# A change to a kernel

A Trainium2 kernel in raw Bass. Each change is traced through the code before it is run; then its result is given, and at the end why.

## The inputs

From the reference program:

~~~python
D_MODEL = 1024
BATCH = 1
SEQ = 256
DEPTH = 1
DEC_BATCH = 8
DEC_SEQ = 16
PAST_LEN = 512
CHUNK = 64
D_CONV_A = D_MODEL
D_CONV_B = D_MODEL
K_A = 3
K_B = 31
N_GROUPS = 4
EXPERTS_PER_GROUP = 8
N_EXPERTS = N_GROUPS * EXPERTS_PER_GROUP
TOP_K_IN_GROUP = 2
D_EXPERT = D_MODEL // 2
RMS_EPS = 1e-6
LN_EPS = 1e-5
SPLITS = (D_CONV_A, 2 * D_CONV_A, 3 * D_CONV_A, 3 * D_CONV_A + D_CONV_B, 3 * D_CONV_A + 2 * D_CONV_B)
IN_COLS = 3 * D_CONV_A + 2 * D_CONV_B + 2 * D_MODEL
kernel_name = "hybrid_shortconv_conformer_hmoe_stream_step"
_drawn_inputs = setup_inputs
def setup_inputs(seed: int = 0) -> dict:
    key = jax.random.key(seed)
    ks = jax.random.split(key, 32)
    f32 = jnp.float32
    nrm = lambda k, shape, s: jax.random.normal(k, shape, f32) * s
    L = DEPTH
    return {
        "x_prompt": nrm(ks[0], (BATCH, SEQ, D_MODEL), 1.0),
        "x_sample": nrm(ks[1], (DEC_BATCH, DEC_SEQ, D_MODEL), 1.0),
        "cache_conv_a": nrm(ks[2], (L, DEC_BATCH, K_A - 1, D_CONV_A), 1.0),
        "cache_conv_b": nrm(ks[3], (L, DEC_BATCH, K_B - 1, D_CONV_B), 1.0),
        "norm1_g": 1.0 + nrm(ks[4], (L, D_MODEL), 0.02),
        "w_in": nrm(ks[5], (L, D_MODEL, IN_COLS), D_MODEL ** -0.5),
        "gate_b": nrm(ks[6], (L, 2 * D_MODEL), 0.02),
        "conv_a_w": nrm(ks[7], (L, K_A, D_CONV_A), K_A ** -0.5),
        "w_out_a": nrm(ks[8], (L, D_CONV_A, D_MODEL), D_CONV_A ** -0.5),
        "conv_b_w": nrm(ks[9], (L, K_B, D_CONV_B), K_B ** -0.5),
        "conv_b_b": nrm(ks[10], (L, D_CONV_B), 0.02),
        "ln_b_g": 1.0 + nrm(ks[11], (L, D_CONV_B), 0.02),
        "ln_b_b": nrm(ks[12], (L, D_CONV_B), 0.02),
        "w_out_b": nrm(ks[13], (L, D_CONV_B, D_MODEL), D_CONV_B ** -0.5),
        "b_out_b": nrm(ks[14], (L, D_MODEL), 0.02),
        "w_o": nrm(ks[15], (L, D_MODEL, D_MODEL), D_MODEL ** -0.5),
        "norm2_g": 1.0 + nrm(ks[16], (L, D_MODEL), 0.02),
        "router_group_w": nrm(ks[17], (L, D_MODEL, N_GROUPS), D_MODEL ** -0.5),
        "router_group_b": nrm(ks[18], (L, N_GROUPS), 0.01),
        "router_expert_w": nrm(ks[19], (L, D_MODEL, N_EXPERTS), D_MODEL ** -0.5),
        "router_expert_b": nrm(ks[20], (L, N_EXPERTS), 0.01),
        "exp_w_gate": nrm(ks[21], (L, N_EXPERTS, D_MODEL, D_EXPERT), D_MODEL ** -0.5),
        "exp_w_up": nrm(ks[22], (L, N_EXPERTS, D_MODEL, D_EXPERT), D_MODEL ** -0.5),
        "exp_w_down": nrm(ks[23], (L, N_EXPERTS, D_EXPERT, D_MODEL), D_EXPERT ** -0.5),
        "final_norm_g": 1.0 + nrm(ks[24], (D_MODEL,), 0.02),
    }
def setup_inputs(seed=0):
    import zlib
    import numpy as np
    out = dict(_drawn_inputs(seed))
    spreads = {}
    factors = {'gate_b': 4.36,
     'ln_b_g': 10.735,
     'ln_b_b': 4.188,
     'b_out_b': 3.543,
     'router_group_b': 14.795,
     'router_expert_b': 11.376,
     'final_norm_g': 8.146,
     'norm2_g': 2.94}
    for name, (base, spread) in spreads.items():
        noise = np.random.default_rng([zlib.crc32(name.encode()), seed]).standard_normal(out[name].shape)
        drawn = base * np.exp(spread * noise) if base else spread * noise
        out[name] = __import__('jax').numpy.asarray(drawn.astype(out[name].dtype))
    for name, factor in factors.items():
        out[name] = (out[name] * factor).astype(out[name].dtype)
    return out
~~~

## The kernel

This version passes the check below. Parts that the changes do not touch are left out, as marked.

~~~python
from contextlib import ExitStack
import concourse.bass as bass
from concourse import mybir
F32 = mybir.dt.float32
F32R = mybir.dt.float32r
I32 = mybir.dt.int32
U32 = mybir.dt.uint32
BF16 = mybir.dt.bfloat16
ALU = mybir.AluOpType
ACT = mybir.ActivationFunctionType
AX = mybir.AxisListType
P = 128
def trunk_program(nc, x_prompt, x_sample, cache_a, cache_b, norm1_g, w_in, gate_b, conv_a_w, w_out_a, conv_b_w,
                  conv_b_b, ln_b_g, ln_b_b, w_out_b, b_out_b, w_o, norm2_g, group_w, group_b, expert_w, expert_b,
                  w_gate, w_up, w_down, final_g, y_prompt, y_sample, new_a_prompt, new_a_sample, new_b_prompt,
                  new_b_sample):
    D = x_prompt.shape[2]
    NP = x_prompt.shape[1]
    NS, TS = x_sample.shape[0], x_sample.shape[1]
    N = NP + NS * TS
    NT = N // P
    KB = D // P
    KA_TAPS, KB_TAPS = conv_a_w.shape[1], conv_b_w.shape[1]
    HA, HB = KA_TAPS - 1, KB_TAPS - 1
    NE, DE = w_gate.shape[1], w_gate.shape[3]
    NG = group_w.shape[2]
    EPG = NE // NG
    HK = DE // P
    T = 64
    TQ = T // 2
    QE = DE // 2
    HALF = 512
    RING = 6
    MAX_ITEMS = NE + 2 * N // T
    R = NG + NE
    BIG = 1.0e30
    PA = HA + NP
    SA = HA + TS
    PB, SB = HB + NP, HB + TS
    WA, WB = PA + NS * SA, PB + NS * SB
    SECTION = {"B": 0, "C": 1, "H": 2, "GA": 3, "GB": 4, "gA": 5, "gB": 6}
    CHUNKS = [("GB", 0), ("GA", 0), ("GB", 1), ("GA", 1), ("C", 0), ("H", 0), ("C", 1), ("H", 1), ("B", 0),
              ("B", 1), ("Wa", 0), ("Wa", 1), ("gA", 0), ("gA", 1), ("gB", 0), ("gB", 1), ("Wb", 0), ("Wb", 1),
              ("Wo", 0), ("Wo", 1)]
    NCH = len(CHUNKS)
    GROUPS = []
# ... lines 47 to 49 left out
    UNITS = 2 * NCH
    UK = KB // 2
    NW = 3
    BY_ACT = ("GB", "C", "Wa", "gA", "gB")
    CHUNK_END = [1 + max(i for i, x in enumerate(GROUPS) if x[2] == q) for q in range(NCH)]
    NBANK = 4
    def group(s, m):
        return [i for i, x in enumerate(GROUPS) if x[0] == s and x[1] == m][0]
    AUX = [("vec", 0, "dve")]
# ... lines 59 to 61 left out
    OUT_TILES = ["ap", "as", "bp", "bs0", "bs1"]
    AUX += [("new", j, "act") for j in range(2 * len(OUT_TILES))]
    AUX += [("mean", 0, "dve"), ("var", 0, "dve")]
    AUX += [("x2T", j, "act" if j % 2 else "dve") for j in range(2 * NT)]
    AUX += [("logit", i, "dve") for i in range(NT)]
    AUX += [("pos", 0, "dve"), ("table", 0, "dve"), ("quarters", 0, "dve")]
    AUX += [("spread", j, "act") for j in range(4)]
    HEAD = 6
    PRODUCTS = {q: [] for q in range(NCH)}
# ... lines 71 to 77 left out
    NPS = 4
    SLICES = {2: 4, 3: 5, 4: 4, 5: 5, 6: 4, 7: 5, 8: 4, 9: 5, 10: 5, 11: 5, 12: 5, 13: 5}
    MEAN_AT, VAR_AT, NEW_AT = 13, 14, 9
    def aux(name, j=0):
        return AUX.index([a for a in AUX if a[0] == name and a[1] == j][0])
    V_N1, V_GATE, V_CA, V_CB = 0, 1, 3, 3 + KA_TAPS
    V_CBB = V_CB + KB_TAPS
    V_LNG, V_LNB, V_BO, V_N2 = V_CBB + 1, V_CBB + 2, V_CBB + 3, V_CBB + 4
    NV = V_N2 + 1
    with ExitStack() as ctx:
        def sb(name, shape, dt=F32):
            return ctx.enter_context(nc.sbuf_tensor(name, shape, dt))
        def sem(name):
            return ctx.enter_context(nc.semaphore(name))
        bank = [ctx.enter_context(nc.psum_tensor(f"bank{i}", [P, 512], F32)) for i in range(8)]
# ... lines 93 to 96 left out
        def at(name, shape, dt, offset):
            return nc.alloc_sbuf_tensor_at(name, shape, dt, offset=offset)
        UNIT = 4 * UK * HALF
        ACTS = 4 * KB * N
# ... lines 101 to 110 left out
        cva_lo = at("cva_lo", [P, KB, N], F32R, same_at + ACTS)
        cvb = at("cvb", [P, KB, N], F32, same_at + 2 * ACTS)
        cvb_lo = at("cvb_lo", [P, KB, N], F32R, same_at + 2 * ACTS)
        n_tok = at("n_tok", [P, NT, D], F32, same_at + 3 * ACTS)
# ... lines 115 to 120 left out
        ua = sb("ua", [P, KB * WA])
# ... lines 122 to 129 left out
        ident = sb("ident", [P, P])
        ones = sb("ones", [P, P])
        ones_b = sb("ones_b", [P, P], BF16)
        before_b = sb("before_b", [P, P], BF16)
# ... lines 134 to 147 left out
        def ua_new(m, tap):
            s = ua_k[:, m, PA:WA].rearrange("p (s n) -> p s n", s=NS)
            return ua_k[:, m, tap:tap + NP], s[:, :, tap:tap + TS]
        def ub_new(m, tap):
            s = ub_k[:, m, PB:WB].rearrange("p (s n) -> p s n", s=NS)
            return ub_k[:, m, tap:tap + NP], s[:, :, tap:tap + TS]
        def both(t):
            return t[:, 0:NP], t[:, NP:N].rearrange("p (s n) -> p s n", s=NS)
        sq = ua[:, 0:KB * N].rearrange("p (k n) -> p k n", k=KB)
        gf = ub[:, D:2 * D]
        junk = ub[:, 2 * D:3 * D]
        rw = ub[:, 3 * D:3 * D + KB * R].rearrange("p (k r) -> p k r", k=KB)
        ua_b, cva_b = ua[:, :].bitcast(BF16), cva[:, :, :].rearrange("p k n -> p (k n)").bitcast(BF16)
        parts = [x.rearrange("p (i d) -> p i d", d=D) for x in
                 (ua_b[:, 0:NT * D], ua_b[:, NT * D:2 * NT * D], cva_b[:, 0:NT * D])]
        pick = cvb[:, 0, 0:NT * T // 2].bitcast(BF16).rearrange("p (i t) -> p i t", i=NT)
        xe = cvb[:, 1:3, :].rearrange("p k n -> p (k n)")[:, 0:KB * T].rearrange("p (k t) -> p k t", k=KB)
        sig = cvb[:, 3:5, :].rearrange("p k n -> p (k n)")[T:2 * T, 0:DE]
        hid = cvb[:, 5:7, :].rearrange("p k n -> p (k n)")[0:T, 0:DE]
        hidT = cvb[:, 7, 0:HK * T].rearrange("p (k t) -> p k t", k=HK)
        diagonal = x2T[:, 0:4, :]
        spread_rows = x2T[:, 4:8, :]
        at_slot = cva[:, 5:7, :]
        rt = tmp[:, :, :].rearrange("p k n -> p (k n)")
        cols = [0]
        def scratch(n, rows=P):
            a = rt[0:rows, cols[0]:cols[0] + n]
            cols[0] += n
            return a
        x_in = sem("x_in")
        vec_in = sem("vec_in")
        cache_in = sem("cache_in")
        rw_in = sem("rw_in")
        rw_scaled = sem("rw_scaled")
        rstd_ready = sem("rstd_ready")
        g_in = sem("g_in")
        unit_in = [sem(f"unit_in{i}") for i in range(NW)]
        hi_ready = sem("hi_ready")
        lo_ready = sem("lo_ready")
        half_done = sem("half_done")
        x_hi_ready = sem("x_hi_ready")
        conv_first = sem("conv_first")
        product_ready = sem("product_ready")
        product_added = sem("product_added")
        in_hi_ready = sem("in_hi_ready")
        in_lo_ready = sem("in_lo_ready")
        v_done = sem("v_done")
        added = sem("added")
        merged_hi_ready = sem("merged_hi_ready")
        merged_lo_ready = sem("merged_lo_ready")
        weights_in = [[sem(f"weights_in{i}_{h}") for h in range(2)] for i in range(RING)]
        consts = sem("consts")
        zero_ready = sem("zero_ready")
        hist_zero = sem("hist_zero")
        ssq_ready = sem("ssq_ready")
        root_in = sem("root_in")
        root_out = sem("root_out")
        normed = sem("normed")
        grp_done = sem("grp_done")
        act_grp = sem("act_grp")
        dve_grp = sem("dve_grp")
        aux_done = sem("aux_done")
        act_aux = sem("act_aux")
        dve_aux = sem("dve_aux")
        conv_b_ops = sem("conv_b_ops")
        conv_a_ops = sem("conv_a_ops")
        dve_chain = sem("dve_chain")
        centred = sem("centred")
        squared = sem("squared")
        scaled = sem("scaled")
        gate_a_merged = sem("gate_a_merged")
        stage_out = [sem(f"stage_out{i}") for i in range(2)]
        tails_ready = sem("tails_ready")
        masks_ready = sem("masks_ready")
        exp_in = sem("exp_in")
        exp_out = sem("exp_out")
        counts_ready = sem("counts_ready")
        tables_ready = sem("tables_ready")
        picked = sem("picked")
        pick_half = sem("pick_half")
        rem_ready = sem("rem_ready")
        gathered = sem("gathered")
        xe_ready = sem("xe_ready")
        gate_up_clear = sem("gate_up_clear")
        gate_up_half = sem("gate_up_half")
        gate_up_done = sem("gate_up_done")
        hid_turned = sem("hid_turned")
        hidT_ready = sem("hidT_ready")
        part_ready = [sem(f"part{i}_ready") for i in range(3)]
        rest_ready = sem("rest_ready")
        sig_ready = sem("sig_ready")
        hid_ready = sem("hid_ready")
        down_half = sem("down_half")
        down_done = sem("down_done")
        y_ready = sem("y_ready")
        slots_ready = sem("slots_ready")
        coefs_ready = sem("coefs_ready")
        diagonal_ready = sem("diagonal_ready")
        own_slot_ready = sem("own_slot_ready")
        back_part = sem("back_part")
        coef_half = sem("coef_half")
        slot_coef_ready = sem("slot_coef_ready")
        y_hi_ready = sem("y_hi_ready")
        back_ready = sem("back_ready")
        combined = sem("combined")
        tile_added = sem("tile_added")
        y_out = sem("y_out")
        def wait_group_read(eng, g):
            by_act = GROUPS[g][0] in BY_ACT
            n = sum((x[0] in BY_ACT) == by_act for x in GROUPS[:g + 1])
            eng.wait_ge(act_grp if by_act else dve_grp, n)
        def wait_aux_read(eng, a):
            n = sum(x[2] == AUX[a][2] for x in AUX[:a + 1])
            eng.wait_ge(act_aux if AUX[a][2] == "act" else dve_aux, n)
        def wait_unit_used(eng, u):
            if u % 2:
                eng.wait_ge(grp_done, CHUNK_END[u // 2])
            else:
                eng.wait_ge(half_done, u // 2 + 1)
        def product_number(kind, m, tap):
            order = [x for q in range(NCH) for x in PRODUCTS[q]]
            return order.index((kind, m, tap)) + 1
# ... lines 270 to 275 left out
        def wide(slot):
            return ring[slot][:, :].rearrange("p (k c) -> p k c", k=KB)
        def deep(slot):
            return ring[slot][:, :].rearrange("p (k c) -> p k c", k=HK)
# ... lines 280 to 303 left out
        OUT_ROWS = [HA, NS * HA, HB, NS // 2 * HB, NS // 2 * HB]
        nbs = new_b_sample.rearrange("l s h d -> (l s h) d")
        OUT_DST = [new_a_prompt.rearrange("l b h d -> (l b h) d"), new_a_sample.rearrange("l s h d -> (l s h) d"),
                   new_b_prompt.rearrange("l b h d -> (l b h) d"), nbs[0:NS // 2 * HB, :], nbs[NS // 2 * HB:, :]]
        OWN_FIRST = 3 + P // TQ
        PRODUCT_COUNT = sum(len(x) for x in PRODUCTS.values())
        CONV_B_OPS = KB * (2 * KB_TAPS - HEAD)
        ACT_AUX_NEW = sum(x[2] == "act" for x in AUX[:aux("mean")])
        WO_LAST = [[i for i, x in enumerate(GROUPS) if x == ("Wo", t, NCH - 1)][0] for t in range(NT)]
        XE = bank[0][:, 0:KB * T]
        HT = bank[2][:, 0:HK * T]
        Y = bank[3]
        def gate_and_up(second):
            return bank[1 + second][:, second * QE:(second + 1) * QE]
        def back(t):
            return bank[4 + 2 * (t % 2)], bank[5 + 2 * (t % 2)]
        block = ctx.enter_context(nc.Block())
        @block.sync
        def _(sp):
# ... lines 323 to 332 left out
            def expert_weights(e, par, first):
                for c, h in ((0, 0), (1, 0), (0, 1), (1, 1), (2, 0), (2, 1)):
# ... lines 335 to 345 left out
                    sp.dma_start(dst[:, blocks, :], src[e, :, blocks, :] if first else
                                 src[bass.ds(e, 1), :, blocks, :].rearrange("e p k c -> p (e k) c"))\
                      .then_inc(weights_in[slot][h], 16)
            expert_weights(0, 0, True)
            expert_weights(1, 1, True)
            sp.wait_ge(tables_ready, 3)
            with sp.Fori(1, NE // 2) as pair:
# ... lines 353 to 356 left out
        def _(pool):
            pool.memset(zero[:], 0.0).then_inc(zero_ready, 1)
            pool.memset(ident[:], 0.0).then_inc(consts, 1)
            pool.memset(ones[:], 1.0).then_inc(consts, 1)
            pool.memset(ones_b[:], 1.0).then_inc(consts, 1)
            pool.wait_ge(consts, 3)
            pool.iota(own_slot[:], pattern=[[0, 3]], base=0, channel_multiplier=1,
                      allow_small_or_imprecise_dtypes=True).then_inc(consts, 1)
            pool.affine_select(out=ident[:], in_=ident[:], pattern=[[1, P]], compare_op=ALU.not_equal, fill=1.0,
                               base=0, channel_multiplier=-1).then_inc(consts, 1)
            pool.affine_select(out=before_b[:], in_=ones_b[:], pattern=[[1, P]], compare_op=ALU.is_gt, fill=0.0,
                               base=0, channel_multiplier=-1).then_inc(consts, 1)
            pool.iota(iota[:], pattern=[[1, T]], base=0, channel_multiplier=0,
                      allow_small_or_imprecise_dtypes=True).then_inc(consts, 1)
            pool.iota(down_rank, pattern=[[-1, NE]], base=NE, channel_multiplier=0,
                      allow_small_or_imprecise_dtypes=True).then_inc(consts, 1)
            pool.iota(pairs_before.rearrange("a (p s) -> a p s", s=2), pattern=[[1, NE // 2 + 1], [1, 2]], base=0,
                      channel_multiplier=0, allow_small_or_imprecise_dtypes=True).then_inc(consts, 1)
            pool.iota(steps[:], pattern=[[TQ, N // TQ - 1]], base=TQ, channel_multiplier=0,
                      allow_small_or_imprecise_dtypes=True).then_inc(consts, 1)
            pool.wait_ge(consts, 10)
            for dst, src in ((table_sums[:, 0:NE], ident[0:NE, 0:NE]),
                             (table_sums[:, NE:2 * NE], before_b[0:NE, 0:NE]),
                             (table_sums[:, 2 * NE:], ones[0:NE, 0:1])):
                pool.tensor_copy(dst, src).then_inc(consts, 1)
            pool.memset(ua_k[:, :, 0:HA], 0.0).then_inc(hist_zero, 1)
            pool.memset(ub_k[:, :, 0:HB], 0.0).then_inc(hist_zero, 1)
            def low_part(u):
                pool.wait_ge(hi_ready, u + 1)
                if u >= NW:
                    wait_unit_used(pool, u - NW)
                pool.tensor_tensor(w_lo[u % NW][:, :, :], raw[u % NW][:, :, :], w_hi[u % NW][:, :, :].bitcast(F32),
                                   ALU.subtract).then_inc(lo_ready, 1)
            low_part(0)
            low_part(1)
            for q, (s, half) in enumerate(CHUNKS):
# ... lines 393 to 395 left out
                for n, (kind, m, tap) in enumerate(todo):
# ... lines 397 to 400 left out
                    if tap > 1:
                        pool.wait_ge(product_added, product_number(kind, m, tap - 1))
                    cv = (cva if kind == "a" else cvb)[:, m, :]
                    pool.tensor_tensor(cv, cv, product[:, (at_n - 1) % NPS, :], ALU.add).then_inc(product_added, 1)
                if q == VAR_AT + 1:
                    for m in range(KB):
                        pool.wait_ge(in_hi_ready, KB + m + 1)
                        pool.tensor_tensor(cvb_lo[:, m, :], cvb[:, m, :], in_hi[:, m, :].bitcast(F32), ALU.subtract)\
                            .then_inc(in_lo_ready, 1)
                if 2 * q + 3 < UNITS and not todo:
# ... lines 411 to 439 left out
        def _(act):
            def load_root_table(n):
                act.activation(zero[:, n:n + 1], zero[:, 0:1], ACT.Sqrt)
# ... lines 443 to 455 left out
            def read_aux(a):
# ... lines 457 to 459 left out
                b = bank[4 + a % 4]
                act.wait_ge(aux_done, a + 1)
                if name == "cb":
                    t, mh = j // 2, j % 2
# ... lines 464 to 487 left out
            def high_part(u):
                act.wait_ge(unit_in[u % NW], 16 * (u // NW + 1))
                if u >= NW:
                    wait_unit_used(act, u - NW)
                act.activation(w_hi[u % NW][:, :, :], raw[u % NW][:, :, :], ACT.Copy).then_inc(hi_ready, 1)
            high_part(0)
            act.wait_ge(dve_aux, 1)
            for k in range(KB):
                a = aux("xT", k)
                act.wait_ge(aux_done, a + 1)
                act.activation(x_hi[:, k, :], bank[4 + a % 4][:, 0:N], ACT.Copy, scale=vec[:, k, V_N1:V_N1 + 1])\
                   .then_inc(x_hi_ready, 1)
# ... lines 500 to 505 left out
            def form_product(kind, m, tap):
                n = product_number(kind, m, tap)
                if n > NPS:
                    act.wait_ge(product_added, n - NPS)
                src, v = (ua_new, V_CA) if kind == "a" else (ub_new, V_CB)
                for x, y in zip(src(m, tap), both(product[:, (n - 1) % NPS, :])):
                    last = act.activation(y, x, ACT.Copy, scale=vec[:, m, v + tap:v + tap + 1])
                last.then_inc(product_ready, 1)
            def high_in(m, src):
                act.activation(in_hi[:, m, :], src, ACT.Copy).then_inc(in_hi_ready, 1)
            for q, (s, half) in enumerate(CHUNKS):
# ... lines 517 to 547 left out
                if q == VAR_AT:
                    for k in range(KB):
                        act.wait_ge(centred, k + 1)
                        act.activation(sq[:, k, :], cvb[:, k, :], ACT.Square).then_inc(squared, 1)
                if q == VAR_AT + 1:
                    act.wait_ge(root_in, 2)
                    act.activation(sq[:, 0, :], sq[:, 1, :], ACT.Sqrt).then_inc(root_out, 1)
                    for k in range(KB):
                        act.wait_ge(scaled, k + 1)
# ... lines 557 to 561 left out
                for g in [i for i, x in enumerate(GROUPS) if x[2] == q]:
                    m = GROUPS[g][1]
                    if q == NEW_AT and m == KB - 1:
                        act.wait_ge(product_added, PRODUCT_COUNT)
                        for a in range(aux("new", 0), aux("mean")):
                            read_aux(a)
                    b = bank[g % NBANK][:, 0:N]
# ... lines 569 to 577 left out
                    elif s == "Wa":
                        if m == 0:
                            act.wait_ge(aux_done, aux("mean"))
                        act.activation(merged[:, m, :], b, ACT.Copy).then_inc(act_grp, 1)
                    elif s == "gA":
# ... lines 583 to 597 left out
                if q == 1:
                    for a in range(aux("ca"), aux("new", 0)):
                        read_aux(a)
            act.wait_ge(conv_b_ops, CONV_B_OPS)
            act.wait_ge(act_aux, ACT_AUX_NEW)
            act.dma_start(gf, final_g.rearrange("(a d) -> a d", a=1).to_broadcast([P, D])).then_inc(g_in, 16)
# ... lines 604 to 628 left out
            def put_on_diagonals(j, column):
                for i in range(NT):
                    act.activation(diagonal[:, j, i * P:(i + 1) * P], ident[:, :], ACT.Copy, scale=column[:, i:i + 1])\
                       .then_inc(diagonal_ready, 1)
# ... lines 633 to 687 left out
        def _(dve):
            chain = [0]
            def link(ins):
                chain[0] += 1
                ins.then_inc(dve_chain, 1)
                dve.wait_ge(dve_chain, chain[0])
            def rms_scale(n_ssq, n_root, src, mid, root, inv):
                dve.wait_ge(ssq_ready, n_ssq)
                dve.tensor_scalar(mid, src, 1.0 / D, 1e-6, ALU.mult, ALU.add).then_inc(root_in, 1)
                dve.wait_ge(root_out, n_root)
                link(dve.reciprocal(inv, root))
            dve.wait_ge(x_in, 32)
            dve.scalar_tensor_tensor(cva[:, :, :].rearrange("p k n -> p (k n)")[:, (NT - 1) * D:NT * D],
# ... lines 701 to 706 left out
            def read_aux(a):
# ... lines 708 to 710 left out
                b = bank[4 + a % 4]
                dve.wait_ge(aux_done, a + 1)
                if name == "vec":
                    dve.tensor_copy(vec[:, :, :].rearrange("p k v -> p (k v)"), b[:, 0:KB * NV]).then_inc(dve_aux, 1)
# ... lines 715 to 736 left out
            for g in range(P // TQ):
                own = own_slot[g * TQ:(g + 1) * TQ, 2:3]
                first_of = TQ if g < 2 else 0
                dve.tensor_scalar(own, own, float(first_of - g * TQ), None, ALU.add).then_inc(own_slot_ready, 1)
            conv_b_at = {}
            ops = [0]
            def conv_b(half, tap):
                for m in range(4 * half, 4 * half + 4):
                    w = vec[:, m, V_CB + tap:V_CB + tap + 1]
                    if half == 1 and tap == HEAD:
                        dve.wait_ge(product_added, product_number("b", m, HEAD - 1))
                    for part, (src, dst) in enumerate(zip(ub_new(m, tap), both(cvb[:, m, :]))):
                        if tap == 0:
                            ins = dve.tensor_scalar(dst, src, w, vec[:, m, V_CBB:V_CBB + 1], ALU.mult, ALU.add)
                        else:
                            if (m, part) in conv_b_at:
                                dve.wait_ge(conv_b_ops, conv_b_at[m, part])
                            ins = dve.scalar_tensor_tensor(dst, src, w, dst, ALU.mult, ALU.add)
                        ins.then_inc(conv_b_ops, 1)
                        ops[0] += 1
                        conv_b_at[m, part] = ops[0]
            def read_group(g):
                s, m, q = GROUPS[g]
                dve.wait_ge(grp_done, g + 1)
                b = bank[g % NBANK]
                if s == "GA":
                    wait_group_read(dve, group("GB", m))
                    for src, t, dst in zip(both(b[:, 0:N]), both(tmp[:, m % 4, :]), ub_new(m, HB)):
                        last = dve.tensor_tensor(dst, src, t, ALU.mult)
                    last.then_inc(dve_grp, 1)
                elif s == "H":
                    wait_group_read(dve, group("C", m))
                    for src, t, dst in zip(both(b[:, 0:N]), both(tmp[:, m % 4, :]), ua_new(m, HA)):
                        last = dve.tensor_tensor(dst, src, t, ALU.mult)
                    last.then_inc(dve_grp, 1)
                elif s == "B":
                    dve.wait_ge(product_added, product_number("a", m, KA_TAPS - 1))
                    dve.tensor_tensor(cva[:, m, :], b[:, 0:N], cva[:, m, :], ALU.mult).then_inc(dve_grp, 1)
                elif s == "Wb":
                    wait_group_read(dve, group("gB", m))
                    dve.wait_ge(gate_a_merged, m + 1)
                    dve.scalar_tensor_tensor(cva[:, m, :], b[:, 0:N], vec[:, m, V_BO:V_BO + 1], cva[:, m, :],
                                             ALU.add, ALU.mult).then_inc(dve_grp, 1)
                    wait_group_read(dve, g)
                    dve.tensor_tensor(merged[:, m, :], merged[:, m, :], cva[:, m, :], ALU.add).then_inc(added, 1)
                else:
                    half = q - (NCH - 2)
                    xs = x_tok[:, m, half * 512:(half + 1) * 512]
                    dve.tensor_tensor(xs, b[:, :], xs, ALU.add).then_inc(dve_grp, 1)
            taps = [(0, k) for k in range(KB_TAPS)] + [(1, k) for k in range(HEAD, KB_TAPS)]
            for q, (s, half) in enumerate(CHUNKS):
                groups = [i for i, x in enumerate(GROUPS) if x[2] == q]
                n_slices = SLICES.get(q, 0)
                for _ in range(min(2, n_slices)):
                    conv_b(*taps.pop(0))
                for j, g in enumerate(groups):
                    if s not in BY_ACT:
                        read_group(g)
                    if 2 + j < n_slices:
                        conv_b(*taps.pop(0))
                if q in (1, 3):
                    wait_group_read(dve, groups[-1])
                if q == 1:
                    read_aux(aux("ca"))
                    dve.wait_ge(hist_zero, 2)
                    for j in range(4):
                        wait_aux_read(dve, aux("cb", j))
                    wait_aux_read(dve, aux("ca"))
                if q == MEAN_AT:
                    assert not taps
                    a = aux("mean")
                    dve.wait_ge(aux_done, a + 1)
                    for k in range(KB):
                        last = dve.scalar_tensor_tensor(cvb[:, k, :], bank[4 + a % 4][:, 0:N], -1.0 / D, cvb[:, k, :],
                                                        ALU.mult, ALU.add)
                        last.then_inc(centred, 1)
                    dve.wait_ge(centred, KB)
                    dve.tensor_copy(small[:, 40:41], small[:, 12:13]).then_inc(dve_aux, 1)
                if q == VAR_AT:
                    a = aux("var")
                    dve.wait_ge(aux_done, a + 1)
                    dve.tensor_scalar(sq[:, 1, :], bank[4 + a % 4][:, 0:N], 1.0 / D, 1e-5, ALU.mult, ALU.add)\
                       .then_inc(dve_aux, 1)
                    wait_aux_read(dve, a)
                    dve.tensor_copy(small[:, 41:42], small[:, 12:13]).then_inc(root_in, 1)
                    dve.wait_ge(root_out, 2)
                    link(dve.reciprocal(sq[:, 2, :], sq[:, 0, :]))
                    for k in range(KB):
                        dve.tensor_tensor(cvb[:, k, :], cvb[:, k, :], sq[:, 2, :], ALU.mult).then_inc(scaled, 1)
            dve.wait_ge(rw_in, 64)
            link(dve.tensor_tensor(rw, rw, vec[:, :, V_N2:V_N2 + 1].to_broadcast([P, KB, R]), ALU.mult))
            dve.tensor_copy(small[:, 37:38], small[:, 12:13]).then_inc(rw_scaled, 1)
            for i in range(NT):
                read_aux(aux("x2T", 2 * i))
            dve.wait_ge(ssq_ready, 2 * NT)
            dve.tensor_scalar(small[:, 4:4 + NT], small[:, 0:NT], 1.0 / D, 1e-6, ALU.mult, ALU.add).then_inc(root_in, 1)
            dve.wait_ge(root_out, 3)
            dve.reciprocal(small[:, 32:32 + NT], small[:, 8:8 + NT]).then_inc(rstd_ready, 1)
            dve.wait_ge(rstd_ready, 1)
            for i in range(NT):
                a = aux("logit", i)
                dve.wait_ge(aux_done, a + 1)
                dve.scalar_tensor_tensor(lg[:, i, :], bank[4 + a % 4][:, 0:R], small[:, 32 + i:33 + i], rbias,
                                         ALU.mult, ALU.add).then_inc(dve_aux, 1)
            wait_aux_read(dve, aux("logit", NT - 1))
            def spread(col, n):
                return col.unsqueeze(2).to_broadcast([P, NT, n])
            def first_max(values, n, best, hot_out, ta):
                link(dve.tensor_reduce(best, values, AX.X, ALU.max))
                link(dve.tensor_tensor(ta, values, spread(best, n), ALU.is_equal))
                link(dve.tensor_tensor(ta, ta, down_rank[:, 0:n].unsqueeze(1).to_broadcast([P, NT, n]), ALU.mult))
                link(dve.tensor_reduce(psum_g, ta, AX.X, ALU.max))
                link(dve.tensor_tensor(hot_out, ta, spread(psum_g, n), ALU.is_equal))
            dve.wait_ge(consts, 13)
            first_max(lg[:, :, 0:NG], NG, gmax, ghot, t0[:, :, 0:NG])
            gpen = t1[:, :, 0:NG]
            link(dve.tensor_scalar(gpen, ghot, BIG, -BIG, ALU.mult, ALU.add))
            link(dve.tensor_tensor(le.rearrange("p i (g e) -> p i g e", g=NG),
                                   lg[:, :, NG:R].rearrange("p i (g e) -> p i g e", g=NG),
                                   gpen.unsqueeze(3).to_broadcast([P, NT, NG, EPG]), ALU.add))
            first_max(le, NE, top[0], hot[0], t0)
            link(dve.scalar_tensor_tensor(le, hot[0], -BIG, le, ALU.mult, ALU.add))
            first_max(le, NE, top[1], hot[1], t0)
            dve.tensor_tensor(both_b, hot[0], hot[1], ALU.add).then_inc(masks_ready, 1)
            dve.tensor_tensor(gexp, lg[:, :, 0:NG], spread(gmax, NG), ALU.subtract).then_inc(exp_in, 1)
            dve.tensor_tensor(dexp, top[1], top[0], ALU.subtract).then_inc(exp_in, 1)
            a = aux("pos")
            b = bank[4 + a % 4]
            dve.wait_ge(aux_done, a + 1)
            link(dve.tensor_copy(cnt, b[0:NE, NT * NE:NT * NE + 1]))
            link(dve.tensor_scalar(more_each, steps[:], cnt, None, ALU.is_lt))
            every_second = more_each[:, 1:N // TQ - 1].rearrange("e (n two) -> e n two", two=2)[:, :, 0]
            link(dve.tensor_reduce(more, every_second, AX.X, ALU.add))
            dve.tensor_scalar(ntile_b, ones[0:NE, :], more, 1.0, ALU.mult, ALU.add).then_inc(counts_ready, 1)
            dve.tensor_copy(t0, b[:, 0:NT * NE].rearrange("p (i e) -> p i e", i=NT)).then_inc(dve_aux, 1)
            a = aux("table")
            b = bank[4 + a % 4]
            dve.wait_ge(aux_done, a + 1)
            wait_aux_read(dve, aux("pos"))
            link(dve.scalar_tensor_tensor(t0, b[:, NE:2 * NE].unsqueeze(1).to_broadcast([P, NT, NE]), float(T), t0,
                                          ALU.mult, ALU.add))
            link(dve.tensor_tensor(hot_slots, hots, t0.unsqueeze(1).to_broadcast([P, 2, NT, NE]), ALU.mult))
            link(dve.tensor_reduce(slot_rem, hot_slots, AX.X, ALU.add))
            dve.tensor_copy(slot_f, slot_rem).then_inc(slots_ready, 1)
            dve.wait_ge(slots_ready, 1)
            def pick_tokens(pick_base, pick_n):
                for i in range(NT):
                    dve.tensor_scalar(pick[:, i, :], iota[:, :], slot_rem[:, 0, i:i + 1], None, ALU.is_equal)\
                       .then_inc(pick_half, 1)
                for i in range(NT):
                    dve.wait_ge(pick_half, pick_base + i + 1)
                    last = dve.scalar_tensor_tensor(pick[:, i, :], iota[:, :], slot_rem[:, 1, i:i + 1],
                                                    pick[:, i, :], ALU.is_equal, ALU.add)
                last.then_inc(picked, 1)
                dve.wait_ge(picked, pick_n + 1)
                dve.tensor_scalar(slot_rem, slot_rem, -float(T), None, ALU.add).then_inc(rem_ready, 1)
                dve.wait_ge(rem_ready, pick_n + 1)
            def take_gathered(n):
                dve.wait_ge(gathered, n)
                dve.tensor_tensor(xe, XE.rearrange("p (k t) -> p k t", k=KB),
                                  vec[:, :, V_N2:V_N2 + 1].to_broadcast([P, KB, T]), ALU.mult).then_inc(xe_ready, 1)
            pick_tokens(0, 0)
            link(dve.tensor_reduce(more, more_each, AX.X, ALU.add))
            dve.tensor_scalar(quarters_b, ones[0:NE, :], more, 1.0, ALU.mult, ALU.add).then_inc(counts_ready, 1)
            dve.wait_ge(part_ready[1], NT)
            dve.tensor_tensor(parts[2][:, NT - 1, :], n_tok[:, NT - 1, :], parts[1][:, NT - 1, :], ALU.subtract)\
# ... lines 903 to 907 left out
            a_q = aux("quarters")
            dve.wait_ge(aux_done, a_q + 1)
            dve.tensor_copy(table[:, 3 * NE + 2:], bank[4 + a_q % 4][0:1, 0:NE]).then_inc(tables_ready, 1)
            dve.wait_ge(tables_ready, 3)
            dve.tensor_copy(small[:, 36:37], small[:, 12:13]).then_inc(dve_aux, 1)
            dve.tensor_copy(small[:, 38:39], small[:, 12:13]).then_inc(dve_aux, 1)
            dve.wait_ge(exp_out, 2)
            link(dve.tensor_reduce(psum_g, gexp, AX.X, ALU.add))
            link(dve.tensor_scalar(coef[1], dexp, 1.0, None, ALU.add))
            link(dve.tensor_tensor(coef[1], coef[1], psum_g, ALU.mult))
            link(dve.reciprocal(coef[0], coef[1]))
            dve.tensor_tensor(coef[1], dexp, coef[0], ALU.mult).then_inc(coefs_ready, 1)
            def add_rows(c):
                for t in range(NT):
                    dve.wait_ge(combined, c * NT + t + 1)
                    dve.wait_ge(tile_added, c * NT + t + 1)
                    for h in range(2):
                        xs = x_tok[:, t, h * HALF:(h + 1) * HALF]
                        last = dve.tensor_tensor(xs, back(t)[h][:, :], xs, ALU.add)
                    last.then_inc(tile_added, 1)
            def next_coefficients(n):
                for c in range(2):
                    dve.scalar_tensor_tensor(at_slot[:, c, :], spread_rows[:, c, :], own_slot[:, 2:3],
                                             spread_rows[:, 2 + c, :], ALU.is_equal, ALU.mult,
                                             accum_out=coef_part[:, c:c + 1]).then_inc(coef_half, 1)
                dve.wait_ge(coef_half, n * 2 + 2)
                for second, found in enumerate((slice(T, P), slice(0, T))):
                    dve.tensor_tensor(slot_coef[T:P, second:second + 1], coef_part[found, 0:1],
                                      coef_part[found, 1:2], ALU.add).then_inc(slot_coef_ready, 1)
# ... lines 937 to 993 left out
            def mean_square(i):
                dve.wait_ge(ssq_ready, 2 * NT + i + 1)
                dve.tensor_scalar(small[:, 20 + i:21 + i], small[:, 16 + i:17 + i], 1.0 / D, 1e-6, ALU.mult, ALU.add)\
                   .then_inc(root_in, 1)
            dve.wait_ge(g_in, 16)
            mean_square(0)
            for i in range(NT):
                dve.wait_ge(root_out, 4 + i)
                link(dve.reciprocal(small[:, 28 + i:29 + i], small[:, 24 + i:25 + i]))
                if i < NT - 1:
                    mean_square(i + 1)
# ... lines 1005 to 1007 left out
        def _(pe):
            def start_aux(a):
                if a >= 4:
                    wait_aux_read(pe, a - 4)
                return bank[4 + a % 4]
            def end_aux(ins):
                ins.then_inc(aux_done, 1)
            pe.wait_ge(consts, 13)
            pe.wait_ge(vec_in, 16 * 9)
            b = start_aux(aux("vec"))
            for m in range(KB):
                last = pe.transpose(b[:, m * NV:(m + 1) * NV], stage[0:NV, 0, m * P:(m + 1) * P], ident[0:NV, 0:NV])
            end_aux(last)
            for k in range(KB):
                b = start_aux(aux("xT", k))
                for i in range(NT):
                    pe.wait_ge(normed, i + 1)
                    last = pe.transpose(b[:, i * P:(i + 1) * P], n_tok[:, i, k * P:(k + 1) * P], ident[:, :])
                end_aux(last)
            def cached_rows():
                pe.wait_ge(cache_in, 32)
                b = start_aux(aux("ca"))
                n = NS * HA
                for m in range(KB):
                    last = pe.transpose(b[:, m * n:(m + 1) * n], stage[0:n, 1, m * P:(m + 1) * P], ident[0:n, 0:n])
                end_aux(last)
                n = NS // 2 * HB
                cache_rows = cvb[:, :, :].rearrange("p k n -> p (k n)")[:, 0:2 * D].rearrange("p (t d) -> p t d", t=2)
                for j in range(4):
                    b = start_aux(aux("cb", j))
                    for m in range(4):
                        c0 = (4 * (j % 2) + m) * P
                        last = pe.transpose(b[:, m * n:(m + 1) * n], cache_rows[0:n, j // 2, c0:c0 + P], ident[0:n, 0:n])
                    end_aux(last)
            def new_rows(t, m):
                if t == 0:
                    return ua_k[:, m, PA - HA:PA]
                if t == 1:
                    return tails[:, m, 0:NS * HA]
                if t == 2:
                    return ub_k[:, m, PB - HB:PB]
                n = NS // 2 * HB
                return tails[:, m, NS * HA + (t - 3) * n:NS * HA + (t - 2) * n]
            def split_products(b, cols, w, x, k, first, last_of_group, weights_move):
                for n, (wp, xp) in enumerate(((w[0], x[0]), (w[0], x[1]), (w[1], x[0]))):
                    start, stop = first and n == 0, last_of_group and n == 2
                    if weights_move:
                        ins = pe.matmul(b, xp[:, k, cols], wp[:, k % UK, :], start=start, stop=stop)
                    else:
                        ins = pe.matmul(b, wp[:, k % UK, cols], xp[:, k, :], start=start, stop=stop)
                return ins
            for q, (s, half) in enumerate(CHUNKS):
                groups = [i for i, x in enumerate(GROUPS) if x[2] == q]
                for h in range(2):
                    u = 2 * q + h
                    pe.wait_ge(lo_ready, u + 1)
                    ready = {"Wa": (in_lo_ready, UK * (h + 1)), "Wb": (in_lo_ready, KB + UK * (h + 1)),
                             "Wo": (merged_lo_ready, UK * (h + 1))}.get(s)
                    if ready:
                        pe.wait_ge(*ready)
                    x = {"Wa": (in_hi, cva_lo), "Wb": (in_hi, cvb_lo), "Wo": (x_hi, merged_lo)}.get(s, (x_hi, x_lo))
                    for j, g in enumerate(groups):
                        if h == 0 and g >= NBANK:
                            wait_group_read(pe, g - NBANK)
                        b = bank[g % NBANK]
                        for kk in range(UK):
                            k = h * UK + kk
                            if u == 0 and j == 0:
                                wait_aux_read(pe, aux("xT", k))
                            if u == 1 and j == 0:
                                wait_aux_read(pe, aux("xT", k))
                            last = split_products(b[:, :] if s == "Wo" else b[:, 0:N], slice(j * P, (j + 1) * P),
                                                  (w_hi[u % NW], w_lo[u % NW]), x, k, k == 0, k == KB - 1, s == "Wo")
                        if h == 1:
                            last.then_inc(grp_done, 1)
                    if h == 0:
                        last.then_inc(half_done, 1)
                if q == 1:
                    cached_rows()
                if q == NEW_AT:
                    pe.wait_ge(tails_ready, 2 * KB)
                    for a in range(aux("new", 0), aux("mean")):
                        t, h = AUX[a][1] // 2, AUX[a][1] % 2
                        b = start_aux(a)
                        for m4 in range(4):
                            last = pe.transpose(b[0:OUT_ROWS[t], m4 * P:(m4 + 1) * P], new_rows(t, 4 * h + m4),
                                                ident[:, :])
                        end_aux(last)
                if q == MEAN_AT:
                    pe.wait_ge(conv_b_ops, CONV_B_OPS)
                    b = start_aux(aux("mean"))
                    for k in range(KB):
                        last = pe.matmul(b[:, 0:N], ones[:, :], cvb[:, k, :], start=(k == 0), stop=(k == KB - 1))
                    end_aux(last)
                if q == VAR_AT:
                    pe.wait_ge(squared, KB)
                    b = start_aux(aux("var"))
                    for k in range(KB):
                        last = pe.matmul(b[:, 0:N], ones[:, :], sq[:, k, :], start=(k == 0), stop=(k == KB - 1))
                    end_aux(last)
            for a in range(aux("x2T", 0), aux("logit", 0)):
                t, h = AUX[a][1] // 2, AUX[a][1] % 2
                b = start_aux(a)
                wait_group_read(pe, WO_LAST[t])
                for k in range(4):
                    last = pe.transpose(b[:, k * P:(k + 1) * P], x_tok[:, t, (4 * h + k) * P:(4 * h + k + 1) * P],
                                        ident[:, :])
                end_aux(last)
            pe.wait_ge(rw_scaled, 1)
            for i in range(NT):
                b = start_aux(aux("logit", i))
                for h in range(2):
                    wait_aux_read(pe, aux("x2T", 2 * i + h))
                for k in range(KB):
                    last = pe.matmul(b[:, 0:R], x2T[:, k, i * P:(i + 1) * P], rw[:, k, :],
                                     start=(k == 0), stop=(k == KB - 1))
                end_aux(last)
            pe.wait_ge(masks_ready, 1)
            b = start_aux(aux("pos"))
            for i in range(NT):
                for j in range(i + 1):
                    pe.matmul(b[:, i * NE:(i + 1) * NE], before_b[:, :] if j == i else ones_b[:, :], both_b[:, j, :],
                              start=(j == 0), stop=(j == i))
            for j in range(NT):
                last = pe.matmul(b[0:NE, NT * NE:NT * NE + 1], both_b[:, j, :], ones_b[:, 0:1],
                                 start=(j == 0), stop=(j == NT - 1))
            end_aux(last)
            pe.wait_ge(counts_ready, 1)
            b = start_aux(aux("table"))
            end_aux(pe.matmul(b[:, 0:2 * NE + 1], ntile_b, table_sums[:, :], start=True, stop=True))
            pe.wait_ge(counts_ready, 2)
            b = start_aux(aux("quarters"))
            end_aux(pe.matmul(b[:, 0:NE], quarters_b, table_sums[:, 0:NE], start=True, stop=True))
            def gather(blocks):
                for k in blocks:
                    for c in range(3):
                        for i in range(NT):
                            last = pe.matmul(XE[:, k * T:(k + 1) * T], parts[c][:, i, k * P:(k + 1) * P],
                                             pick[:, i, :], start=(c == 0 and i == 0), stop=(c == 2 and i == NT - 1))
                if KB - 1 in blocks:
                    last.then_inc(gathered, 1)
            def spread(j):
                pe.wait_ge(diagonal_ready, (j + 1) * NT)
                b = start_aux(aux("spread", j))
                end_aux(pe.matmul(b[:, 0:N], ones[:, :], diagonal[:, j, :], start=True, stop=True))
            spread(0)
            spread(1)
            pe.wait_ge(picked, 1)
            for part in part_ready:
                pe.wait_ge(part, NT)
            wait_group_read(pe, len(GROUPS) - 1)
            gather(range(KB))
# ... lines 1160 to 1165 left out
            def combine(t, c):
                pe.wait_ge(tile_added, c * NT + (NT, NT - 1, NT + 1)[t])
                for h, b in enumerate(back(t)):
                    for part, y in enumerate((y_hi, y_lo)):
                        last = pe.matmul(b[:, :], back_to[:, t * P:(t + 1) * P], y[:, h * HALF:(h + 1) * HALF],
                                         start=(part == 0), stop=(part == 1))
                last.then_inc(combined, 1)
            def gate_up(part, slots, second):
                for k in range(part * KB // 2, (part + 1) * KB // 2):
                    for q in range(4):
                        last = pe.matmul(gate_and_up(second)[q * TQ:(q + 1) * TQ, :],
                                         xe[:, k, second * TQ:(second + 1) * TQ],
                                         wide(slots[q // 2])[:, k, q % 2 * QE:(q % 2 + 1) * QE],
                                         start=(k == 0), stop=(k == KB - 1))
                return last
            def item(i, slots, filled, c, second_slots):
                pe.wait_ge(xe_ready, i + 1)
                for part, done in enumerate((gate_up_half, gate_up_done)):
                    pe.wait_ge(weights_in[slots[0]][part], filled)
                    pe.wait_ge(weights_in[slots[1]][part], filled)
                    with pe.If(second_slots):
                        gate_up(part, slots, 1)
                    gate_up(part, slots, 0).then_inc(done, 1)
                pe.wait_ge(y_ready, i + 2)
                if c is not None:
# ... lines 1191 to 1208 left out
                pe.wait_ge(hidT_ready, i + 1)
                for part, done in enumerate((down_half, down_done)):
                    pe.wait_ge(weights_in[slots[2]][part], filled)
                    for k in range(part * HK // 2, (part + 1) * HK // 2):
                        for h in range(2):
                            last = pe.matmul(Y[h * T:(h + 1) * T, :], hidT[:, k, :],
# ... lines 1215 to 1238 left out
_INS = ["x_prompt", "x_sample", "cache_conv_a", "cache_conv_b", "norm1_g", "w_in", "gate_b", "conv_a_w", "w_out_a",
# ... lines 1240 to 1242 left out
def kernel(**inputs):
# ... lines 1244 to 1248 left out
    for name in _INS:
        a = np.ascontiguousarray(inputs[name])
        arrays[f"in_{name}"] = a
        args.append(nc.dram_tensor(f"in_{name}", a.shape, mybir.dt.from_np(a.dtype), kind="ExternalInput").ap())
    xp, xs, ca, cb = (inputs[n].shape for n in _INS[:4])
    outs = [xp, xs, (ca[0], xp[0]) + tuple(ca[2:]), ca, (cb[0], xp[0]) + tuple(cb[2:]), cb]
    for i, shape in enumerate(outs):
        args.append(nc.dram_tensor(f"out_{i}", tuple(shape), F32, kind="ExternalOutput").ap())
# ... lines 1257 to 1260 left out
~~~

## The check

Each version is built for the chip and then run in the instruction-level simulator with its race detector on. The run must end, and the outputs must be finite and agree with the reference within bounds. A version can fail by a data race, a semaphore race, a deadlock, NaN or inf, wrong values, a read of memory that it has not written, or a refusal by the build. The simulator fills memory that was never written with NaN and refuses most reads of bytes that still belong to an earlier tile.

## Change 1, to the kernel above

~~~diff
--- before.py
+++ after.py
@@ -214,6 +214,7 @@
         dve_chain = sem("dve_chain")
         centred = sem("centred")
         squared = sem("squared")
+        blocks_summed = sem("blocks_summed")
         scaled = sem("scaled")
         gate_a_merged = sem("gate_a_merged")
         stage_out = [sem(f"stage_out{i}") for i in range(2)]
@@ -804,6 +805,15 @@
                     wait_aux_read(dve, aux("ca"))
                 if q == MEAN_AT:
                     assert not taps
+                    dve.wait_ge(aux_done, aux("mean"))
+                    for m, part in ((m, part) for m in range(KB) for part in range(2)):
+                        dve.wait_ge(conv_b_ops, conv_b_at[m, part])
+                    link(dve.tensor_tensor(sq[:, 0, :], cvb[:, 0, :], cvb[:, 1, :], ALU.add))
+                    for k in range(2, KB):
+                        last = dve.tensor_tensor(sq[:, 0, :], sq[:, 0, :], cvb[:, k, :], ALU.add)
+                        if k < KB - 1:
+                            link(last)
+                    last.then_inc(blocks_summed, 1)
                     a = aux("mean")
                     dve.wait_ge(aux_done, a + 1)
                     for k in range(KB):
@@ -813,6 +823,13 @@
                     dve.wait_ge(centred, KB)
                     dve.tensor_copy(small[:, 40:41], small[:, 12:13]).then_inc(dve_aux, 1)
                 if q == VAR_AT:
+                    dve.wait_ge(squared, 1)
+                    for k in range(1, KB):
+                        dve.wait_ge(squared, k + 1)
+                        last = dve.tensor_tensor(sq[:, 0, :], sq[:, 0, :], sq[:, k, :], ALU.add)
+                        if k < KB - 1:
+                            link(last)
+                    last.then_inc(blocks_summed, 1)
                     a = aux("var")
                     dve.wait_ge(aux_done, a + 1)
                     dve.tensor_scalar(sq[:, 1, :], bank[4 + a % 4][:, 0:N], 1.0 / D, 1e-5, ALU.mult, ALU.add)\
@@ -1094,17 +1111,11 @@
                                                 ident[:, :])
                         end_aux(last)
                 if q == MEAN_AT:
-                    pe.wait_ge(conv_b_ops, CONV_B_OPS)
-                    b = start_aux(aux("mean"))
-                    for k in range(KB):
-                        last = pe.matmul(b[:, 0:N], ones[:, :], cvb[:, k, :], start=(k == 0), stop=(k == KB - 1))
-                    end_aux(last)
+                    pe.wait_ge(blocks_summed, 1)
+                    end_aux(pe.matmul(start_aux(aux("mean"))[:, 0:N], ones[:, :], sq[:, 0, :], start=True, stop=True))
                 if q == VAR_AT:
-                    pe.wait_ge(squared, KB)
-                    b = start_aux(aux("var"))
-                    for k in range(KB):
-                        last = pe.matmul(b[:, 0:N], ones[:, :], sq[:, k, :], start=(k == 0), stop=(k == KB - 1))
-                    end_aux(last)
+                    pe.wait_ge(blocks_summed, 2)
+                    end_aux(pe.matmul(start_aux(aux("var"))[:, 0:N], ones[:, :], sq[:, 0, :], start=True, stop=True))
             for a in range(aux("x2T", 0), aux("logit", 0)):
                 t, h = AUX[a][1] // 2, AUX[a][1] % 2
                 b = start_aux(a)
~~~

### Trace

1. The hunks in order.
 - Semaphores: one new name, `blocks_summed`.
 - DVE at MEAN_AT (q=13): waits on `aux_done` and `conv_b_ops`, then seven adds of the `cvb` blocks into `sq[:, 0, :]`. The last add increments `blocks_summed`.
 - DVE at VAR_AT (q=14): waits on `squared`, then seven adds of `sq[:, 1..7, :]` into `sq[:, 0, :]`, with a second `blocks_summed` increment.
 - PE at both places: eight accumulating matmuls become one over `sq[:, 0, :]`. The waits `conv_b_ops >= CONV_B_OPS` and `squared >= KB` become `blocks_summed >= 1` and `>= 2`.

2. Shapes. N = 256 + 8*16 = 384 and KB = 8. `sq` is `ua[:, 0:3072]` in F32. WA = 258 + 8*18 = 402, so `ua` has 3216 columns and the view fits. Each new add reads two [128, 384] F32 SBUF operands that both start at partition 0, so they share a quadrant. The matmul writes 384 fp32 columns, under the 512 of a bank. No memory is allocated. The printed semaphores number around a hundred, against the 256 on the core, of which some are reserved.

3. Does the mean sum read finished `cvb` blocks? `conv_b` runs 31 taps on half 0 (4 blocks * 2 parts * 31 = 248 ops) and 25 on half 1 (200 ops). The total is 448 = 8*(62-6) = `CONV_B_OPS`. The new loop waits on all 16 entries of `conv_b_at`, each the number of the last op on that block part, and the largest is 448. `assert not taps` guarantees that all were issued. The DVE waits therefore cover what PE's removed wait covered. Pool also added products into blocks 4 to 7. The line `dve.wait_ge(product_added, product_number("b", m, HEAD - 1))` before tap 6 put those adds ahead of the DVE ops.

4. Same-engine hazards in the mean sum. The Trainium skill's Vector page says the drain does not make a same-engine read-after-write safe, so each step of the chain needs a wait. Add 0+1 is linked, k=2..6 are linked, and k=7 reads the linked result of k=6 and carries `blocks_summed`. Every dependent pair has an increment and a wait on `dve_chain`. `link` counts at build time, so the extra links only shift later values in the same closure. The printed waits on `dve_chain` are all in `link`.

5. The riskiest point: `sq[:, 0, :]` is now written at the end of q=13, whereas the earlier first write was ACT's Square in q=14. Who still reads `ua` columns 0..383 (block 0 only, since WA = 402)?
 - PE's "new" transposes read `ua_k[:, m, PA - HA:PA]`, columns 256 and 257 of block 0. `dve.wait_ge(aux_done, aux("mean"))` needs the count equal to the index of "mean", which means every earlier aux, including all ten "new" ones, has completed.
 - The tails copies out of `ua` come before those transposes through `pe.wait_ge(tails_ready, 2 * KB)`, so the same wait covers them.
 - ACT's `form_product("a", m, tap)` reads `ua_new`. Its `product_ready` precedes Pool's add, and DVE in chunks B (q=8, 9) waits `product_added` for `("a", m, KA_TAPS - 1)`. The line `tap > 1` chains later adds to earlier ones, and ACT completes in queue order to `product_ready`.
 - The instruction for tap 0 of conv a is in left-out lines; its result must already lie in `cva` before Pool adds onto it.
 - DVE's own writes of `ua` in "H" carry `dve_grp`; ACT consumed them before the product and tail semaphores above.

6. Could another buffer in `ua` be live then? `parts[0]` and `parts[1]` are bf16 views of `ua` that feed the gather much later. `merged` is written from q=10 and read at q=18, across the old eight-block write of `sq`, so it cannot share these bytes. The placement lines are left out, but that survival shows the point.

7. PE mean matmul. It waits `blocks_summed >= 1`, then `start_aux` waits for the ACT read of aux a-4, as before. `start=True, stop=True` makes it a single group that overwrites. The output is the sum over partitions of the block sum, broadcast to all partitions, the same quantity as the eight accumulated terms. Only fp32 rounding order changes.

8. WAR on `cvb`. DVE writes centred values after `aux_done >= a + 1`, which follows PE, which follows the last add. All summing reads of `cvb` are then complete. The `centred` writes do not touch `sq`.

9. Does ACT's Square into `sq[:, 0, :]` race with PE's mean read or DVE's sum? ACT waits `centred >= 1`, which is behind DVE's `aux_done` wait for the mean matmul. The path is DVE sum, PE, DVE, ACT, all by completion semaphores.

10. Variance sum. First trip k=1: `squared >= 2`, and sq0 += sq1 is linked. Middle trip k=4: `squared >= 5`, linked. Last trip k=7: `squared >= 8`, increment `blocks_summed` to 2. In-place add with identical source and destination is element for element, and `tensor_tensor` has no 2-port mode. PE reads sq0 after value 2. DVE then writes `sq[:, 1, :]` after `aux_done`; its own reader at k=1 was linked, and PE no longer reads block 1. ACT's root writes `sq[:, 0, :]` after `root_in >= 2`, which is behind the same `aux_done`, hence after PE's read.

11. Cycles? At the end of q=13 DVE waits for "new" transposes issued at the end of PE's q=9, and for its own ops. PE then waits for DVE, which needs nothing from PE's q=14. In q=14 ACT does its squares before its gB reads, each behind its `centred` wait. DVE reads no gB group, so it reaches the sum and needs only `squared`. PE finishes the q=14 groups, then waits for 2. ACT's q=14 reads follow the squares and do not wait for the variance. No loop forms.

12. Semaphore discipline. `blocks_summed` is incremented only by DVE, the second time after DVE has waited on PE's mean matmul, so neither wait can be met by the wrong increment. ACT's later `conv_b_ops >= CONV_B_OPS` still reaches 448.

13. Forecast: no fault is found. The riskiest access is the early DVE write of `sq[:, 0, :]` over `ua`, closed by `dve.wait_ge(aux_done, aux("mean"))` with the `product_added` waits of chunk B. The remaining doubt lies in the left-out placement and tap-0 lines. A pass is expected.

Verdict before the run: it passes the check (chance of passing: 91 in 100).

### Result

The version passed the check.

## Why change 1 passed

A near version failed with a data race:

~~~text
RaceCondition: Single-core race (core 0)
WRITE(ua) without proper synchronization with prior op READ(ua) which is Activation instruction #178, but this WRITE is only synchronized with Activation instructions through #177.
Prior Instruction I-905 : ACT Activation wait:S[dve_grp]>=16 out=[dt.float32@n_tok_72_set:[[3072, 128], [1, 16]]] in=[dt.float32@ua_set+274:[[3216, 128], [18, 8], [1, 2]], 0, 1, 0] func=ActivationFunctionType.Copy  update:S[tails_ready]++1
[cut]
~~~

From that version to this one:

~~~diff
--- before.py
+++ after.py
@@ -806,4 +806,5 @@
                 if q == MEAN_AT:
                     assert not taps
+                    dve.wait_ge(aux_done, aux("mean"))
                     for m, part in ((m, part) for m in range(KB) for part in range(2)):
                         dve.wait_ge(conv_b_ops, conv_b_at[m, part])
~~~

The easiest place to break is the first DVE add into `sq[:, 0, :]`. `sq` is `ua[:, 0:KB * N]`, so that write covers columns 0 to 383 of `ua`, which lie in block 0 of `ua_k`.

In the old code, after the H chunks had filled `ua`, the first printed write there was ACT's own `Square`, behind `act.wait_ge(centred, k + 1)`, which follows PE's mean matmul and so PE's `tails_ready` wait. The new write comes before that chain, so it needs a wait of its own.

That wait is `dve.wait_ge(aux_done, aux("mean"))`. It holds DVE until all ten "new" auxes are complete. PE issued them after `pe.wait_ge(tails_ready, 2 * KB)`, so the ACT copies that increment `tails_ready` are complete too.

The near version differs in that line alone. Its message names ACT I-905 as the reader: it reads `ua_set+274` with pattern `[18, 8], [1, 2]` and updates `tails_ready`. Seven of its eight column pairs, 274–275 to 382–383, lie under the new write. The write's instruction is not named; it is likely the first linked add. The `conv_b_ops` and chunk B `product_added` waits were present there and did not order this copy.

The rule that an overwrite must be ordered after another engine's read comes from the message and from the skill's overview, which calls unsynchronised access a hazard. Behaviour on the chip is not run.

The trace in hindsight. The forecast was right. Step 5 decided it: it found the early write over `ua` and closed both the tails copies and the "new" transposes with the `aux_done` wait. The near run confirms the tails part.

One detail of step 6, "read at q=18", has no printed line behind it. The printed read of `merged` is DVE's add in "Wb", at q=16 and 17. It still spans the old squares at q=14, so the conclusion stands.

Steps 5 and 6 rested partly on left-out lines, the tap-0 work of conv a and the buffer placement. The pass settles both for the simulator only.

To carry over. When a reduction moves to another engine and reuses a scratch view as its output, list every earlier reader of the underlying buffer, copies on other engines included, and find the wait that orders the new first write after each one.
